# A change to a kernel

A Trainium2 kernel in Tile. Each change is traced through the code before it is run; then its result is given, and at the end why.

## The inputs

From the reference program:

~~~python
D_MODEL = 1024
BATCH = 1
SEQ = 256
DEPTH = 2
HEAD_DIM = 64
D_MIX = D_MODEL
GROUP_W = D_MIX // 4
N_HEADS_A = GROUP_W // HEAD_DIM
N_HEADS_B = GROUP_W // HEAD_DIM
N_GROUPS_C = 4
N_GROUPS_D = 4
MOBA_BLOCK = 256
MOBA_TOPK = 3
QBLOCK = 128
ROPE_THETA = 500000.0
ROPE_DIM = HEAD_DIM // 4
SGU_CHUNK = 128
POOL_WINDOWS = (2, 4, 8, 16)
D_FF = 2816
CONV_WIDTH = 3
DN_ALPHA = (2 * DEPTH) ** 0.25
DN_BETA = (8 * DEPTH) ** -0.25
LN_EPS = 1e-5
IN_SIZES = (GROUP_W, GROUP_W, GROUP_W, GROUP_W, GROUP_W, GROUP_W, N_HEADS_B, GROUP_W, GROUP_W, GROUP_W)
IN_SPLITS = tuple(int(s) for s in np.cumsum(IN_SIZES)[:-1])
N_IN = int(sum(IN_SIZES))
CHUNK = 64
DN_HEADS = 8
DN_DK = 128
DN_DV = 128
DN_WIDTH = DN_HEADS * DN_DK
CONV_K = 4
SA_HEADS = 8
SA_HD = 128
SA_WIDTH = SA_HEADS * SA_HD
IDX_HEADS = 8
IDX_HD = 64
TOPK_MAX = 256
Q_BLOCK = 128
XA_HEADS = 4
XA_HD = 256
XA_WIDTH = XA_HEADS * XA_HD
N_MEM = 256
ROPE_DIV = 4
D_FF_2 = ((8 * D_MODEL // 3 + 255) // 256) * 256
def setup_inputs(seed=0):
    out = dict(first_inputs(seed))
    for name, value in second_inputs(seed + 1).items():
        if name != "x":
            out[name + "_2"] = value
    return out
def setup_inputs(seed=0):
    import zlib
    import numpy as np
    out = dict(_drawn_inputs(seed))
    spreads = {}
    factors = {'b_forget': 33.104,
     'sgu_ln_g': 3.576,
     'sgu_ln_b': 5.495,
     'norm_mem_2': 8.0,
     'dn_norm_2': 14.483,
     'norm_final_2': 8.074,
     'norm_ffn_2': 5.857}
    for name, (base, spread) in spreads.items():
        noise = np.random.default_rng([zlib.crc32(name.encode()), seed]).standard_normal(out[name].shape)
        drawn = base * np.exp(spread * noise) if base else spread * noise
        out[name] = __import__('jax').numpy.asarray(drawn.astype(out[name].dtype))
    for name, factor in factors.items():
        out[name] = (out[name] * factor).astype(out[name].dtype)
    return out
~~~

## The kernel

This version passes the check below. Parts that the changes do not touch are left out, as marked.

~~~python
import math
from collections import deque
from contextlib import ExitStack
import numpy as np
import concourse.bass as bass
import concourse.tile as tile
from concourse import mybir
from concourse._compat import with_exitstack
F32 = mybir.dt.float32
F32R = mybir.dt.float32r
I32 = mybir.dt.int32
AF = mybir.ActivationFunctionType
ALU = mybir.AluOpType
AX = mybir.AxisListType.X
PSUM = bass.MemoryType.PSUM
DRAM = bass.MemoryType.DRAM
L = 2
D = 1024
S = 256
KT = 8
DFF = 2816
NEG = -1e30
ALPHA = (2 * L) ** 0.25
THETA = 500000.0
DQ, DK, DV, DZ, DB, DA = 0, 1024, 2048, 3072, 4096, 4104
SQ, SK, SV, IQ, IK, IW, XQ, GL = 4112, 5136, 6160, 7184, 7696, 7760, 7768, 8792
def _host_consts():
# ... lines 28 to 46 left out
    for lev in range(2):
        b = np.arange(64) // (16 << lev)
        lm[:, lev, :] = np.tile((b[:, None] // 2 == b[None, :] // 2) & (b[:, None] < b[None, :]), (2, 1))
# ... lines 50 to 58 left out
_C = {}
_o = 0
for _n, _w in (("tri", 128), ("cmask", 256), ("mnegt", 128), ("adm", 256), ("rope", 64), ("invs", 24), ("blk", 8)):
    _C[_n] = (_o, _o + _w)
    _o += _w
CW = _o
NS = 60
NHL = 2
NRAW = 3
CHAIN, SLACK = -1, 0.2
LOG = None
NAMES = None
class Fut:
    def __init__(self):
        self.at = None
        self.val = None
class Proc:
    def __init__(self, gen, prio, seq):
        self.gen, self.prio, self.seq = gen, prio, seq
        self.queue = deque()
        self.cond = None
        self.last = 0.0
        self.done = False
class Order:
    LAT = 0.2
    def __init__(self):
        self.clock = {"pe": 0.0, "act": 0.0, "dve": 0.0}
        self.now = self.dma = 0.0
        self.table = None
        self.ready = {}
        self.psum = set()
        self.procs = []
        self.seq = 0
        self.tok = {}
        self.new_bank = None
        self.cur = None
    def spawn(self, gen, prio=1):
        def go():
            self.seq += 1
            self.procs.append(Proc(gen, prio, self.seq))
        self.later(go)
    def later(self, fn):
        if self.cur is None:
            fn()
        else:
            self.cur.queue.append((None, 0.0, (), (), fn))
    def op(self, eng, cost, reads, writes, fn):
        self.cur.queue.append((eng, cost, reads, writes, fn))
    def set(self, f, val=True, extra=0.0):
        p = self.cur
        def go():
            f.at, f.val = max(p.last, self.now) + self.LAT + extra, val
        self.later(go)
    def give(self, name, n=1, extra=0.0):
        p = self.cur
        def go():
            self.tok[name].extend([max(p.last, self.now) + self.LAT + extra] * n)
        self.later(go)
    def t_of(self, key):
        return self.ready.get(key, 1e18)
    def when(self, c):
        if c is None:
            return 0.0
        if isinstance(c, (int, float)):
            return c
        if isinstance(c, Fut):
            return c.at
        if isinstance(c, tuple) and c and isinstance(c[0], str):
            have = self.tok[c[0]]
            if len(have) < c[1]:
                return None
            have.sort()
# ... lines 131 to 133 left out
        if isinstance(c, (list, tuple)):
            m = 0.0
            for x in c:
                w = self.when(x)
                if w is None:
                    return None
                m = max(m, w)
            return m
        return self.ready.get(c.tensor.name)
    def resume(self, p):
        c, val = p.cond, None
        if isinstance(c, tuple) and c and isinstance(c[0], str):
            have = self.tok[c[0]]
            have.sort()
            del have[:c[1]]
# ... lines 149 to 153 left out
        try:
            p.cond = p.gen.send(val)
        except StopIteration:
            p.done = True
        self.cur = None
    def run(self):
        while self.procs:
            live = sorted(self.procs, key=lambda q: (q.prio() if callable(q.prio) else q.prio, q.seq))
            nxt, moved = None, False
            for p in live:
                while p.queue and p.queue[0][0] is None:
                    p.queue.popleft()[4]()
                    moved = True
                if not p.queue:
                    if p.done:
                        self.procs.remove(p)
                        moved = True
                        continue
                    w = self.when(p.cond)
                    if w is None:
                        continue
                    if w <= self.now:
                        self.resume(p)
                        moved = True
                        break
                    nxt = w if nxt is None else min(nxt, w)
            if moved:
                continue
            best = {}
            for p in live:
                if not p.queue:
                    continue
                eng, cost, reads, writes, fn = p.queue[0]
                s = max([self.clock[eng], self.now] + [self.t_of(k) for k in reads])
                if eng not in best or s < best[eng][0] - (SLACK if best[eng][2] < 0 else 1e-9):
                    best[eng] = (s, p, p.prio() if callable(p.prio) else p.prio)
            pick = min(best.values(), key=lambda b: b[0], default=None)
            if pick is not None and pick[0] > 1e17:
                pick = None
            if pick is None or (nxt is not None and nxt < pick[0]):
                if nxt is None:
                    raise RuntimeError("stuck: " + str([(p.gen.__qualname__, p.cond) for p in live]) + str({k: len(v) for k, v in self.tok.items()}))
                self.now = nxt
                continue
            s, p, _ = pick
            eng, cost, reads, writes, fn = p.queue.popleft()
            self.now = s
            if callable(cost):
                cost = cost()
            if eng == "pe" and LOG is not None and s > self.clock[eng] + 0.3:
                LOG.append((self.clock[eng], s, p.gen.__qualname__.split(".")[-1], "",
                            [(q.gen.__qualname__.split(".")[-1], str(q.cond)[:60], q.queue[0][0] if q.queue else None) for q in live if q.prio == 9]))
            end = s + cost
            self.clock[eng] = end
            p.last = max(p.last, end)
            for k in writes:
                self.ready[k] = max(self.ready.get(k, 0.0), end + self.LAT)
            r = fn()
            if NAMES is not None:
                NAMES[getattr(getattr(r, "ins", r), "name", None)] = (p.gen.__qualname__.split(".")[-1], round(s, 2), round(end, 2))
TABLES = {AF.Exp: "e", AF.Ln: "l", AF.Sigmoid: "s", AF.Silu: "u", AF.Gelu: "g", AF.Sin: "n"}
def _size(ap):
    n = 1
    for s in ap.shape[1:]:
        n *= s
    return n
class Eng:
    def __init__(self, o, eng, kind):
        self._o, self._e, self._k = o, eng, kind
    def __getattr__(self, name):
        f = getattr(self._e, name)
        o, kind = self._o, self._k
        def call(out, *a, rkeys=None, wkeys=None, **k):
            ins = [x for x in list(a) + [v for q, v in k.items() if q != "accum_out"] if hasattr(x, "tensor")]
            n = _size(out)
            if name in ("tensor_reduce", "bn_stats", "max"):
                n = _size(ins[0])
            ps = out.tensor.name in o.psum or any(x.tensor.name in o.psum for x in ins)
            reads = rkeys if rkeys is not None else [x.tensor.name for x in ins]
            writes = wkeys if wkeys is not None else [out.tensor.name]
            if k.get("accum_out") is not None:
                writes = writes + [k["accum_out"].tensor.name]
            if kind == "V":
                rate = 1.92e3 if name in ("tensor_copy", "tensor_scalar") and not ps else 0.96e3
                ptr = sum(hasattr(x, "tensor") for x in a[1:3]) if name == "tensor_scalar" else \
                    int(name == "scalar_tensor_tensor" and hasattr(a[1], "tensor"))
                o.op("dve", 0.069 + 0.04 * ptr + n / rate * (8 if name == "reciprocal" else 1), reads, writes, lambda: f(out, *a, **k))
            else:
                base = (0.052 if ps else 0.094) + n / 1.2e3
                base += 0.09 * (hasattr(k.get("bias"), "tensor") + (k.get("accum_out") is not None)) + 0.05 * hasattr(k.get("scale"), "tensor")
                tb = TABLES.get(a[1]) if name == "activation" else None
                def cost():
                    if tb and tb != o.table:
                        o.table = tb
                        return base + 1.28
                    return base
                o.op("act", cost, reads, writes, lambda: f(out, *a, **k))
        return call
class Ten:
    def __init__(self, o, eng):
        self._o, self._e = o, eng
    def matmul(self, out, lhsT, rhs, start, stop, dep=True):
        n = _size(rhs)
        if lhsT.dtype == F32:
            c = max(4.15 * n, 256) / (2.4e3 if lhsT.shape[-1] > 64 else 4.8e3)
        else:
            c = 0.002 + n / 2.4e3 if n >= 256 else 0.21
        self._o.op("pe", c, [lhsT.tensor.name, rhs.tensor.name] if dep else (), [out.tensor.name],
                   lambda: self._e.matmul(out, lhsT, rhs, start=start, stop=stop))
    def transpose(self, out, in_, ident):
        self._o.op("pe", 0.109, [in_.tensor.name], [out.tensor.name], lambda: self._e.transpose(out, in_, ident))
@with_exitstack
def stack_kernel(ctx: ExitStack, tc: tile.TileContext, A: dict, out: bass.AP, dbg=None):
    nc = tc.nc
    o = Order()
    V, SC, PE, GP = Eng(o, nc.vector, "V"), Eng(o, nc.scalar, "S"), Ten(o, nc.tensor), nc.gpsimd
    def pool(name, bufs, **k):
        return ctx.enter_context(tc.tile_pool(name=name, bufs=bufs, **k))
    const = pool("const", 1)
    wraw = pool("wraw", NRAW)
    wsp = pool("wsp", NHL)
    ps = pool("ps", 8, space=PSUM)
    dram = pool("dram", 1, space=DRAM)
    s2 = pool("s2", NS)
    small = pool("small", 2)
    ctx.enter_context(tc.manual_schedule())
    def show(name, t, ap):
        if dbg is not None and name in dbg:
            store(dbg[name][:, t], ap)
    def bank():
        t_ = ps.tile([128, 512], F32, tag="ps", name="ps")
        o.psum.add(t_.tensor.name)
        return t_
    o.new_bank = bank
    o.tok = {"ps": [0.0] * 8, "s2": [0.0] * NS, "raw": [0.0] * NRAW, "hl": [0.0] * NHL}
    ONE = ("ps", 1)
    def slot(shape, name, dt=F32):
        return s2.tile(shape, dt, tag="s2", name=name)
    def S2(n):
        return ("s2", n)
    def r32(ap):
        return ap.bitcast(F32)
    def load(eng, dst, src, us=3.0):
        key = dst.tensor.name
        def go():
            eng.dma_start(dst, src)
            o.ready[key] = max(o.ready.get(key, 0.0), o.now + us)
        o.later(go)
    def store(dst, src):
        o.later(lambda: nc.sync.dma_start(dst, src))
    ident = const.tile([128, 128], F32, name="ident")
    load(nc.sync, ident, A["c_id"])
    xres = [const.tile([128, D], F32, name=f"xres{t}") for t in range(2)]
    load(nc.sync, xres[0], A["x"][0, 0:128, :], 4.0)
    cst = const.tile([128, CW], F32, name="cst")
    C = {n: cst[:, a:b] for n, (a, b) in _C.items()}
    tri, cmask, mnegt, adm, blk = C["tri"], C["cmask"], C["mnegt"], C["adm"], C["blk"]
    lm = const.tile([128, 2, 64], I32, name="lm")
    pcols = {}
    row = [0]
    spans = []
    def pack(name, ap, per):
        n = 1
        for d in ap.shape:
            n *= d
        flat = bass.AP(tensor=ap.tensor, offset=ap.offset, ap=[[128, n // 128], [1, 128]])
        for i in range(n // 128 // per):
            pcols[f"{name}{i}"] = row[0] + i * per
        spans.append((row[0], flat))
        row[0] += n // 128
    pack("pscale", A["pool_scale"], 2)
# ... lines 325 to 335 left out
    pcol = const.tile([128, nslot, 128], F32, name="pcol")
    pcolf = pcol.rearrange("p a b -> p (a b)")
    def pc(name, i, n=1):
        a = pcols[name] + i
        return pcolf[:, a:a + n]
    def bcast(ap1, n, offset=0):
        return bass.AP(tensor=ap1.tensor, offset=ap1.offset + offset, ap=[[0, 128], [1, n]])
    def small_bc(name, ap1, n):
        t_ = const.tile([128, n], F32, name=name)
        load(GP, t_, bcast(ap1, n))
        return t_
    one = const.tile([128, 1], F32, name="one")
# ... lines 348 to 378 left out
    def rsqrt(y, v, n):
        t_ = small.tile([128, n], F32, tag=f"rs{n}", name="rs")
        V.tensor_scalar(t_.bitcast(I32), v.bitcast(I32), 1, None, op0=ALU.logical_shift_right)
        V.tensor_scalar(y.bitcast(I32), t_.bitcast(I32), -1.0, float(0x5F3759DF), op0=ALU.mult, op1=ALU.add)
        for _ in range(3):
            V.tensor_tensor(t_, y, y, op=ALU.mult)
            V.scalar_tensor_tensor(t_, t_, -0.5, v, op0=ALU.mult, op1=ALU.mult)
            V.scalar_tensor_tensor(y, t_, 1.5, y, op0=ALU.add, op1=ALU.mult)
    def rsqrt1(y, v, scale, eps):
        vs = small.tile([128, 4], F32, tag="rsv", name="rsv")
        t_ = small.tile([128, 1], F32, tag="rs1", name="rs")
        V.tensor_scalar(vs[:, 0:1], v, scale, eps, op0=ALU.mult, op1=ALU.add)
        V.tensor_scalar(t_.bitcast(I32), vs[:, 0:1].bitcast(I32), 1, None, op0=ALU.logical_shift_right)
        for i, c in enumerate((64.0, 16.0, 4.0)):
            V.tensor_scalar(vs[:, i + 1:i + 2], vs[:, 0:1], c, None, op0=ALU.mult)
        V.tensor_scalar(y.bitcast(I32), t_.bitcast(I32), -1.0, float(0x5F3759DF - 3 * 2 ** 23 - 2 ** 31), op0=ALU.mult, op1=ALU.add)
        for i in range(3):
            V.scalar_tensor_tensor(t_, y, vs[:, i + 1:i + 2], y, op0=ALU.mult, op1=ALU.mult)
            V.scalar_tensor_tensor(y, t_, -3.0, y, op0=ALU.add, op1=ALU.mult)
    def log1pexp(dst, x_, n):
        a = small.tile([128, n], F32, tag=f"lp_a{n}", name="lp_a")
        u = small.tile([128, n], F32, tag=f"lp_u{n}", name="lp_u")
        d = small.tile([128, n], F32, tag=f"lp_d{n}", name="lp_d")
        m = small.tile([128, n], F32, tag=f"lp_m{n}", name="lp_m")
# ... lines 403 to 415 left out
        V.tensor_tensor(dst, u, m, op=ALU.add)
    def split(hi, lo, src):
        SC.copy(hi, src)
        V.tensor_tensor(lo, src, r32(hi), op=ALU.subtract)
    stream = []
    weights = []
    class W:
        def __init__(self, parts, kt, n, whole=False):
            self.parts, self.kt, self.n, self.whole = parts, kt, n, whole
            self.raw, self.got = Fut(), Fut()
            weights.append(self)
    def wcols(ap, n=256):
        return W([(ap, 0, n)], KT, n)
    def wrows(ap):
        return W([(ap, 0, D)], 2, D)
    def loader():
        for i, w in enumerate(weights):
            yield ("raw", 1)
            if i == 1:
                load(nc.sync, xres[1], A["x"][0, 128:256, :], 8.0)
            if i == 2:
                load(nc.sync, cst, A["c_f32"], 13.0)
            w.t_raw = wraw.tile([128, w.kt, w.n], F32, tag="raw", name="raw")
            for ap, a, n in w.parts:
                nc.sync.dma_start(w.t_raw[:, :, a:a + n], ap.rearrange("(k p) n -> p k n", p=128))
            o.dma = max(o.dma, o.now) + w.kt * w.n * 512 / 358e3
            w.raw.at = o.dma + 2.0
    def spent(w):
        o.give("raw" if w.whole else "hl")
    class Split:
        def __init__(self):
            self.at = {"hi": 0, "lo": 0}
        def prio(self, which):
            return lambda: -0.5 if self.at[which] <= state["used"] + 1 else 0.7
        def run(self, which):
            for i, w in enumerate(weights):
                self.at[which] = i
                if w.whole:
                    if which == "hi":
                        yield w.raw
                        w.cuts = [(0, w.t_raw.tensor.name + "/w")]
                        o.ready[w.cuts[0][1]] = w.raw.at
                    continue
                if which == "hi":
                    yield w.raw
                    yield ("hl", 1)
                    w.hi = wsp.tile([128, w.kt, w.n], F32R, tag="hi", name="whi")
                    w.lo = wsp.tile([128, w.kt, w.n], F32R, tag="lo", name="wlo")
                    w.name = w.hi.tensor.name
                    w.got.at = 0.0
                else:
                    yield w.got
                st = max(1, 512 // w.n)
                cuts = [(k, slice(0, w.n)) for k in range(0, w.kt, st)] if w.n <= 512 else \
                    [(k, slice(c, c + 512)) for k in range(w.kt) for c in range(0, w.n, 512)]
                w.cuts = [(k, f"{w.name}/{j}") for j, (k, c) in enumerate(cuts)]
                for j, (k, c) in enumerate(cuts):
                    ks_ = slice(k, min(k + st, w.kt))
                    key = f"{w.name}/{j}"
                    if which == "hi":
                        SC.copy(w.hi[:, ks_, c], w.t_raw[:, ks_, c], rkeys=[], wkeys=[key + "h"])
                    else:
                        V.tensor_tensor(w.lo[:, ks_, c], w.t_raw[:, ks_, c], r32(w.hi[:, ks_, c]), op=ALU.subtract,
                                        rkeys=[key + "h"], wkeys=[key])
                if which == "lo":
                    o.give("raw")
    def sub(pair, k, ts=slice(None)):
        hi, lo = pair
        return hi[k // 2][:, k % 2, ts], lo[k // 2][:, k % 2, ts]
    def prod3(p, ah, al, bh, bl, first, last):
        PE.matmul(p, ah, bh, start=first, stop=False, dep=False)
        PE.matmul(p, ah, bl, start=False, stop=False, dep=False)
        PE.matmul(p, al, bh, start=False, stop=last, dep=False)
    class X:
        def __init__(self):
            self.f = [Fut(), Fut()]
            self.pair = None
        def new(self, name):
            self.pair = ([slot([128, 2, S], name + "h", F32R) for _ in range(4)],
                         [slot([128, 2, S], name + "l", F32R) for _ in range(4)])
            return self
    def upto(w, k):
        def f():
            t_ = 0.0
            for k0, key in getattr(w, "cuts", [(0, "")]):
                if k0 < k:
                    if key not in o.ready:
                        return None
                    t_ = max(t_, o.ready[key])
            return t_
        return f
    def using(w):
        def go():
            state["used"] = weights.index(w)
        o.later(go)
# ... lines 511 to 529 left out
    def half_tm(p, t, w, x):
        for k0 in range(0, KT, 4):
            yield upto(w, k0 + 4)
            for k in range(k0, k0 + 4):
                if w.whole:
                    PE.matmul(p, x.whole[k // 2][:, k % 2, t * 128:t * 128 + 128], w.t_raw[:, k, :], start=k == 0, stop=k == KT - 1, dep=False)
                    continue
                xh, xl = sub(x.pair, k, slice(t * 128, t * 128 + 128))
                prod3(p, xh, xl, w.hi[:, k, :], w.lo[:, k, :], k == 0, k == KT - 1)
# ... lines 539 to 551 left out
    def run_tm_wide(w, x, cb):
        ps_ = []
        using(w)
        for t in range(2):
            p = yield ONE
            yield x.f[t]
            yield from half_tm(p[:, :w.n], t, w, x)
            ps_.append(p)
        spent(w)
        o.spawn(cb(ps_), 0)
    class KAcc:
        def __init__(self, n):
            self.n, self.i, self.acc = n, 0, None
            self.f = [Fut(), Fut()]
    def run_k(ks, chunks):
# ... lines 567 to 571 left out
        for t in range(2):
# ... lines 573 to 587 left out
            if base + len(chunks) == ks.n:
                o.set(ks.f[t])
    def add(gen):
        stream.append(gen)
    def run_stream():
        for g in stream:
            yield from g
    def call(fn):
        fn()
        return
        yield
    def turn(src):
        yield [src]
        p = yield ONE
        p = p.rearrange("p (f t) -> p f t", f=2)
        for f in range(2):
            for t in range(2):
                PE.transpose(p[:, f, t * 128:t * 128 + 128], src[:, t, f * 128:f * 128 + 128], ident)
        yield [p]
        return p
# ... lines 608 to 638 left out
    def square_sum(dst, src):
        ss = small.tile([128, 2], F32, tag="ss", name="ss")
        for h in range(2):
            SC.activation(dst[h], src[h], AF.Square, accum_out=ss[:, h:h + 1])
        return ss
    def rms(rs, ss):
        s1 = small.tile([128, 1], F32, tag="ss1", name="ss1")
        yield [ss]
        V.tensor_tensor(s1, ss[:, 0:1], ss[:, 1:2], op=ALU.add)
        rsqrt1(rs, s1, 1.0 / D, 1e-6)
        yield [rs]
    def rms_scale(dst, src):
        rs = small.tile([128, 1], F32, tag="rstd", name="rstd")
        yield from rms(rs, square_sum(dst, src))
        SC.activation(dst[0], src[0], AF.Copy, scale=rs)
        V.tensor_scalar(dst[1], src[1], rs, None, op0=ALU.mult)
    def halves(t):
        return [xres[t][:, h * 512:h * 512 + 512] for h in range(2)]
    mnT_d = [dram.tile([128, 2, S], F32, name=f"mnT{q}") for q in range(4)]
# ... lines 658 to 701 left out
    def prep(l):
        x = X()
        mx.update(l=l, x=x)
        add(call(lambda: o.spawn(mem_x(l, x), 3)))
    def drop():
        mx["l"] = None
        add(call(lambda: o.give("s2", 4)))
    gr_d = [dram.tile([2, 8, 128], F32, name=f"gr{l}") for l in range(L)]
    cr_d = [dram.tile([4, S], F32, name=f"cr{l}") for l in range(L)]
    mkv_d = [[dram.tile([128, 2, 2, 256], F32, name=f"mkv{l}{h}") for h in range(4)] for l in range(L)]
# ... lines 712 to 716 left out
            def put(p, l=l, u=u):
                yield S2(1)
                yield [p]
                st = slot([128, 2, 256], "mst")
                SC.copy(st, p)
                o.give("ps")
                store(mkv_d[l][u % 4][:, u // 4], st)
                o.give("s2", 1, 2.0)
# ... lines 725 to 733 left out
    rope2 = const.tile([128, 2, 96], F32, name="rope2")
    def rope_tables():
# ... lines 736 to 746 left out
        def parts(x_, k):
            o_, left = [], x_
            for _ in range(k):
                e = math.floor(math.log2(left))
                q = 2.0 ** (e - 5)
                c_ = math.floor(left / q) * q
                o_.append(c_)
                left -= c_
            return o_
        TWO_PI = 2 * math.pi
# ... lines 757 to 779 left out
    def rope(x_, tab, nh, half):
        rd = 2 * half
        a = small.tile([128, 2, nh, rd], F32, tag=f"ra{nh * rd}", name="ra")
        b = small.tile([128, 2, nh, rd], F32, tag=f"rb{nh * rd}", name="rb")
        def tb(lo, hi):
            return tab[:, :, None, lo:hi].to_broadcast([128, 2, nh, hi - lo])
        V.tensor_tensor(a, x_[:, :, :, :rd], tb(0, rd), op=ALU.mult)
        V.tensor_tensor(b[:, :, :, :half], x_[:, :, :, half:rd], tb(rd, rd + half), op=ALU.mult)
        V.tensor_tensor(b[:, :, :, half:], x_[:, :, :, :half], tb(rd + half, 2 * rd), op=ALU.mult)
        V.tensor_tensor(x_[:, :, :, :rd], a, b, op=ALU.add)
    def acq(n):
        yield S2(n)
    def hold(f, own=True):
        def cb(p):
            if own:
                yield S2(1)
            yield [p]
            t_ = slot([128, 2, 256], "hold")
            SC.copy(t_, p)
            o.give("ps")
            o.set(f, t_)
        return cb
# ... lines 802 to 817 left out
    def attn2(scores, addm, scale, v_of, put):
        Pt = [slot([128, 2, 128], "P0"), slot([128, 2, 256], "P1")]
        for t in range(2):
            kw = 128 * (t + 1)
            P_ = Pt[t]
            nm = small.tile([128, 2], F32, tag="nm", name="nm", bufs=4)
            sm = small.tile([128, 2], F32, tag="sm", name="sm", bufs=4)
# ... lines 825 to 853 left out
    def layer_norm(ks, g, b, l, x, name):
        yield S2(8)
        gb = []
        for ap in (A[g][l], A[b][l]):
            for h in range(2):
                t_ = slot([128, 512], "lngb")
                load(GP, t_, bcast(ap, 512, h * 512))
                gb.append(t_)
        if x is not None:
            yield ks.f[0]
            yield S2(8)
            x.new("xT")
        left = [0, 1]
        def part(t):
# ... lines 868 to 871 left out
            st = small.tile([128, 4], F32, tag="lst", name="lst")
            mn = small.tile([128, 2], F32, tag="mn", name="mn")
            rs = small.tile([128, 1], F32, tag="rstd", name="rstd")
            for h in range(2):
                V.scalar_tensor_tensor(s_[h], xres[t][:, h * 512:h * 512 + 512], ALPHA, ks.acc[t][h], op0=ALU.mult, op1=ALU.add,
                                       accum_out=st[:, h:h + 1])
            o.give("ps", 2)
# ... lines 879 to 884 left out
            rsqrt1(rs, mn[:, 1:2], 1.0 / D, 1e-5)
            if x is None:
                for h in range(2):
                    V.scalar_tensor_tensor(s_[h], s_[h], mn[:, 0:1], gb[h], op0=ALU.add, op1=ALU.mult)
                    V.scalar_tensor_tensor(halves(t)[h], s_[h], rs, gb[2 + h], op0=ALU.mult, op1=ALU.add)
                o.give("s2")
                end(t)
                return
            nb = small.tile([128, 1], F32, tag="nb", name="nb")
# ... lines 894 to 898 left out
            yield from to_fm(x, s_, t, pc(f"{g}{l}", 0, 8), pc(f"{b}{l}", 0, 8), tmp)
            o.give("s2", 1)
        def keep(t, s_):
            yield x.f[t]
            for h in range(2):
                V.tensor_tensor(s_[h], s_[h], gb[h], op=ALU.mult)
                V.tensor_tensor(halves(t)[h], s_[h], gb[2 + h], op=ALU.add)
            end(t)
        def end(t):
            show(name, t, xres[t])
            o.set(f_x[name][t])
            left.remove(t)
            o.give("s2", 2 if left else 6)
        for t in range(2):
            o.spawn(part(t), CHAIN)
    f_x = {}
    def norm_in(fprev, gain, x):
        yield fprev[0]
        yield S2(12)
        x.new("hT")
        def part(t):
            yield fprev[t]
            xn = [slot([128, 512], "xn") for _ in range(2)]
            yield from rms_scale(xn, halves(t))
            yield from to_fm(x, xn, t, pc(gain, 0, 8))
            o.give("s2", 2)
        for t in range(2):
            o.spawn(part(t), CHAIN)
    def residual(ks, f, name):
        for t in range(2):
            yield ks.f[t]
            for h in range(2):
                c = slice(h * 512, h * 512 + 512)
                V.tensor_tensor(xres[t][:, c], xres[t][:, c], ks.acc[t][h], op=ALU.add)
            o.give("ps", 2)
            o.set(f[t])
            show(name, t, xres[t])
    def first_block(l, xT, x_next):
        win = A["w_in"][l]
        pw = small.tile([128, 2, 64], F32, tag="pw", name="pw", bufs=2)
        spill = small.tile([128, 4, 16], F32, tag="spill", name="spill", bufs=1)
        yT = [Fut() for _ in range(4)]
        def new_y():
            return slot([128, 2, S], "yh", F32R), slot([128, 2, S], "yl", F32R)
        def small_attn(fq, fk, fv, addm, q, nfree):
            qT = yield fq
# ... lines 945 to 948 left out
            for par in range(2):
# ... lines 950 to 954 left out
                def scores(p, i, t, kw):
                    PE.matmul(p, qT[r, i, t * 128:t * 128 + 128], kT[r, i, :kw], start=True, stop=True)
                def put(i):
                    return yp[r, i, :]
                    yield
                def am(t):
                    if add_:
                        return add_[t]
                    m = cmask[:, 128:256] if t == 0 else cmask
                    return m[:, None, :].to_broadcast([128, 2, 128 * (t + 1)])
                yield from attn2(scores, am, 0.125, lambda k, i: v_[:, k, (2 * i + par) * 64:(2 * i + par) * 64 + 64], put)
                yield [yp]
                split(y[0][r], y[1][r], yp[r])
                o.give("ps")
                o.give("s2", 4 + (2 if addm else 0))
# ... lines 970 to 973 left out
        def b_v(ps_):
# ... lines 975 to 977 left out
            fl = small.tile([128, 2, 4], F32, tag="fl", name="fl", bufs=1)
# ... lines 979 to 983 left out
            lp = small.tile([128, 8], F32, tag="lpo", name="lpo", bufs=1)
            flf = fl.rearrange("p t h -> p (t h)")
            yield from log1pexp(lp, flf, 8)
            lf = small.tile([128, 2, 4], F32, tag="lf", name="lf", bufs=1)
            lff = lf.rearrange("p t h -> p (t h)")
            V.scalar_tensor_tensor(lff, flf, 0.0, lp, op0=ALU.min, op1=ALU.subtract)
            nlf = small.tile([128, 2, 4], F32, tag="nlf", name="nlf", bufs=1)
# ... lines 991 to 1000 left out
            cr = small.tile([4, S], F32, tag="cr", name="cr", bufs=1)
            SC.copy(cr, p[:4, 128:384])
            cq = small.tile([128, 2, 4], F32, tag="cqs", name="cqs", bufs=1)
# ... lines 1004 to 1006 left out
            yield [cr]
            store(cr_d[l], cr)
            o.set(f_gate, extra=2.5)
        f_gate = Fut()
# ... lines 1011 to 1056 left out
        def c_v(p):
# ... lines 1058 to 1064 left out
            m8 = small.tile([128, 8], F32, tag="m8", name="m8", bufs=1)
            v8 = small.tile([128, 8], F32, tag="v8", name="v8", bufs=1)
            r8 = small.tile([128, 8], F32, tag="r8", name="r8", bufs=1)
# ... lines 1068 to 1105 left out
        def bands():
            yield S2(2)
            band = slot([128, 4, 128], "band")
            load(GP, band, A["c_band"][0:128])
            band1 = slot([128, 4, 128], "band1")
            load(GP, band1, A["c_band"][128:256])
            load(GP, spill, A["c_spill"])
            load(GP, pw, A["pool_w"][l].rearrange("(a b) c d -> (b c) a d", b=2))
            o.set(f_band, (band, band1))
# ... lines 1115 to 1171 left out
        def conv3(i, s_):
            def cb(p):
# ... lines 1174 to 1197 left out
                h = slot([128, 2, S], "hh", F32R), slot([128, 2, S], "hl", F32R)
                split(h[0], h[1], g)
                o.give("s2", 2)
                o.set(hs[i], h)
            return cb
        def down(*ii):
            add(run_k(ks2, [(wrows(wdn[i * 256:i * 256 + 256, :]), hs[i]) for i in ii]))
        for i in range(11):
# ... lines 1206 to 1211 left out
            if i >= 2:
                down(i - 2)
            if l == 0 and i == 4:
                add(call(lambda: o.spawn(rope_tables(), 4)))
        add(call(lambda: o.give("s2", 8)))
# ... lines 1217 to 1222 left out
    def mix_in(l, f_in):
        add(call(lambda: o.spawn(norm_in(f_in, f"nmix{l}", mixT[l]), CHAIN)))
    mixT = [X() for _ in range(L)]
    def second_block(l, f_out):
        hT = mixT[l]
        win = A["w_in_2"][l]
        nt = small.tile([128, 2, 88], F32, tag="nt", name="nt", bufs=1)
        beta = small.tile([128, 2, 8], F32, tag="beta", name="beta", bufs=1)
        ga = small.tile([128, 2, 8], F32, tag="ga", name="ga", bufs=1)
        gc = small.tile([128, 2, 8], F32, tag="gc", name="gc", bufs=1)
        egl = small.tile([128, 8], F32, tag="egl", name="egl", bufs=1)
        eg1 = small.tile([128, 8], F32, tag="eg1", name="eg1", bufs=1)
        f_nt, f_g, f_z = Fut(), Fut(), Fut()
        def narrow(p):
# ... lines 1237 to 1254 left out
            lp = small.tile([128, 16], F32, tag="lpo2", name="lpo2", bufs=1)
# ... lines 1256 to 1258 left out
            ea = small.tile([128, 8], F32, tag="ea", name="ea", bufs=1)
# ... lines 1260 to 1270 left out
            gr = small.tile([16, 128], F32, tag="gr", name="gr", bufs=1)
            SC.copy(gr, p[:16, 32:160])
            yield [gr]
            store(gr_d[l].rearrange("t h i -> (t h) i"), gr)
            V.tensor_copy(gc.rearrange("p t h -> p (t h)"), p[:, 0:16])
            V.tensor_tensor(egl, p[:, 16:24], gc[:, 0, :], op=ALU.subtract)
# ... lines 1277 to 1283 left out
        def index():
            yield f_nt
            iw = small.tile([128, 2, 8], F32, tag="iw", name="iw", bufs=1)
            V.tensor_scalar(iw, nt[:, :, 80:88], float(8 ** -0.5 * 64 ** -0.5), None, op0=ALU.mult)
            ik = small.tile([128, 2, 2, 64], F32, tag="ik", name="ik", bufs=1)
            ikT = small.tile([128, S], F32, tag="ikT", name="ikT", bufs=1)
# ... lines 1290 to 1294 left out
            for t in range(2):
                PE.transpose(p[:, t * 128:t * 128 + 128], ik[:, t].rearrange("p a d -> p (a d)"), ident)
            yield [p]
            SC.copy(ikT, p[:, 0:256])
            o.give("ps")
            iqT = []
            for u in range(2):
                iqT.append((yield fiq[u]))
            yield [ikT]
            order = (0, 2, 4, 6, 1, 3, 5, 7)
            scs = [slot([128, 256], "sc")[:, :128 * (t + 1)] for t in range(2)]
            wks = [slot([128, 256], "wk")[:, :128 * (t + 1)] for t in range(2)]
            for t in range(2):
                kw = 128 * (t + 1)
                per = 512 // kw
                sc = scs[t]
                for h0 in range(0, 8, per):
                    p = yield ONE
                    p = p.rearrange("p (h k) -> p h k", k=kw)
                    for h in range(per):
                        hh = order[h0 + h]
                        r = slice((hh % 2) * 64, (hh % 2) * 64 + 64)
                        PE.matmul(p[:, h, :], iqT[hh // 4][r, (hh // 2) % 2, t * 128:t * 128 + 128], ikT[r, :kw], start=True, stop=True)
# ... lines 1318 to 1322 left out
                    for h in range(per):
                        base = (adm[:, 128:256] if t == 0 else adm) if h0 + h == 0 else sc
                        V.scalar_tensor_tensor(sc, rl[:, h, :], iw[:, t, order[h0 + h]:order[h0 + h] + 1], base, op0=ALU.mult, op1=ALU.add)
            o.give("s2", 4)
            for r_ in range(8):
                for t in range(2):
                    m8 = small.tile([128, 8], F32, tag="mx8", name="mx8")
# ... lines 1330 to 1339 left out
        def conv4(col, dst, f):
            def cb(p):
                yield S2(1)
                d = dst()
                if not isinstance(d, list):
                    d = yield from d
                yield [p]
# ... lines 1347 to 1360 left out
        def delta(g, fk, fq, fv, fz):
# ... lines 1362 to 1364 left out
            def kq_alloc():
                if "kq" not in st:
                    st["kq"] = [slot([128, 2, S], "kq") for _ in range(2)]
                return st["kq"]
            def dst(a):
                def f():
                    kq = kq_alloc()
                    return [kq[h][:, a, :] for h in range(2)]
                return f
            def mm4(p, lhs, rhs):
                for t in range(2):
                    for h in range(2):
                        PE.matmul(p[:, t, h, :], lhs(t, h), rhs(t, h), start=True, stop=True)
            def bk():
                p = yield ONE
                return p.rearrange("p (t h i) -> p t h i", t=2, h=2)
            def proc():
# ... lines 1382 to 1387 left out
                ssq = small.tile([128, 2, 2, 2], F32, tag="ssq", name="ssq", bufs=4)
                ktm = slot([128, 2, 128], "ktm")
                for a in range(2):
# ... lines 1391 to 1395 left out
                    for t in range(2):
                        for h in range(2):
                            junk = small.tile([128, 128], F32, tag="junk", name="junk")
# ... lines 1399 to 1405 left out
                rk = small.tile([128, 2, 2, 2], F32, tag="rk", name="rk", bufs=4)
                rsqrt(rk.rearrange("p a t h -> p (a t h)"), ssf, 8)
                nk = small.tile([128, 2, 2], F32, tag="nk", name="nk", bufs=4)
                V.tensor_tensor(nk, ssq[:, 0], rk[:, 0], op=ALU.mult)
                sneg = small.tile([128, 2, 2], F32, tag="sneg", name="sneg", bufs=4)
                V.scalar_tensor_tensor(sneg, rk[:, 0], -1.0, rk[:, 0], op0=ALU.mult, op1=ALU.mult)
                V.tensor_tensor(sneg, sneg, beta[:, :, hs], op=ALU.mult)
                ksc = small.tile([128, 2], F32, tag="ksc", name="ksc", bufs=4)
# ... lines 1414 to 1424 left out
                PA = [slot([128, 2, 2, 128], "PA") for _ in range(2)]
                Q = slot([128, 2, 2, 128], "Q")
                Qf = Q.rearrange("p t h i -> p (t h) i")
                W_ = slot([128, 2, 2, 128], "W")
# ... lines 1429 to 1465 left out
                def bk64():
                    p = yield ONE
                    return p[:, :256].rearrange("p (n c) -> p n c", c=64)
                def mm64(p, lhs, rhs, pairs):
                    for n in range(4):
                        for r, to in pairs:
                            PE.matmul(p[to, n, :], lhs(n, r), rhs(n, r), start=True, stop=True)
                def An(n, r, c):
                    return PA[n // 2][r, n % 2, 0, c]
# ... lines 1475 to 1503 left out
                R = yield st["f_R"]
                z_ = yield fz
                yield [Q]
                def mm2(lhs, rhs):
                    p = yield ONE
                    p = p.rearrange("p (h i) -> p h i", i=128)[:, :2]
                    for h in range(2):
                        PE.matmul(p[:, h, :], lhs(h), rhs(h), start=True, stop=True)
                    yield [p]
                    return p
                od = slot([128, 2, 2, 128], "od")
                XS = V1
# ... lines 1516 to 1545 left out
                so = small.tile([128, 2, 2], F32, tag="so", name="so")
                for t in range(2):
                    for h in range(2):
                        junk = small.tile([128, 128], F32, tag="junk", name="junk")
                        SC.activation(junk, od[:, t, h, :], AF.Square, accum_out=so[:, t, h:h + 1])
                yield [so]
                rq = small.tile([128, 2, 2], F32, tag="rq", name="rq")
                V.tensor_scalar(rq, rk[:, 1], -(128 ** -0.5), None, op0=ALU.mult)
                v4 = small.tile([128, 2, 2], F32, tag="vo8", name="vo8")
# ... lines 1555 to 1557 left out
                ro = small.tile([128, 2, 2], F32, tag="ro", name="ro")
# ... lines 1559 to 1576 left out
            def vals():
# ... lines 1578 to 1580 left out
                R = slot([128, 2, 2, 128], "R")
# ... lines 1582 to 1592 left out
            def vdst():
                yield S2(1)
                st["vf"] = slot([128, 2, S], "vf")
                return [st["vf"][:, i, :] for i in range(2)]
            def gate_z(p):
                yield [p]
                z_ = slot([128, 2, 2, 128], "zs")
                SC.activation(z_, p.rearrange("p t (h d) -> p t h d", h=2), AF.Silu)
                o.give("ps")
                yield [z_]
                zf = z_.rearrange("p t h d -> p (t h) d")
                V.tensor_tensor(zf, zf, dnn[:, None, l * 128:l * 128 + 128].to_broadcast([128, 4, 128]), op=ALU.mult)
                o.set(fz, z_)
            st["f_nk"], st["f_R"] = Fut(), Fut()
            return dst, vdst, gate_z, proc, vals
        def delta_units(g):
            fk, fq, fv, fz = Fut(), Fut(), Fut(), Fut()
            dst, vdst, gate_z, proc, vals = delta(g, fk, fq, fv, fz)
            add(call(lambda: (o.spawn(proc(), 1 + g * 0.1), o.spawn(vals(), 1 + g * 0.1))))
            for base, d, f in ((DK, dst(0), fk), (DQ, dst(1), fq), (DV, vdst, fv)):
                c0 = base + g * 256
                add(run_fm(wcols(win[:, c0:c0 + 256]), hT, conv4(c0, d, f)))
            c0 = DZ + g * 256
            add(run_tm([wcols(win[:, c0:c0 + 256])], hT, [gate_z]))
# ... lines 1617 to 1626 left out
            def put(i):
                return op_[:, i, :]
                yield
            def scores(p, i, t, kw):
                PE.matmul(p, qT[:, i, t * 128:t * 128 + 128], kT[:, i, :kw], start=True, stop=True)
# ... lines 1632 to 1642 left out
        def sel_units(g):
            fk, fq, fv = Fut(), Fut(), Fut()
            for base, f in ((SK, fk), (SQ, fq)):
                c0 = base + g * 256
                add(run_tm([wcols(win[:, c0:c0 + 256])], hT, [roped(f, rope2[:, :, 0:64], 2, 16, False)]))
            c0 = SV + g * 256
            add(run_tm([wcols(win[:, c0:c0 + 256])], hT, [hold(fv, False)]))
            add(call(lambda: o.spawn(sel(g, fk, fq, fv), 0.5)))
# ... lines 1651 to 1653 left out
        def mematt(h, fq):
# ... lines 1655 to 1666 left out
            nm = small.tile([128, 2], F32, tag="nm2", name="nm2")
            sm = small.tile([128, 2], F32, tag="sm2", name="sm2")
# ... lines 1669 to 1680 left out
            PT = xq
# ... lines 1682 to 1697 left out
        def branch(i, ox, fs, first, f_m=None):
            for u in range(4):
                fg = Fut()
                def gate(p, u=u, fg=fg):
                    yield S2(1)
                    yield [p]
                    gt = slot([128, 2, S], "gt")
                    for f in range(2):
                        SC.activation(gt[:, f, :], p[:, f, :], AF.Sigmoid, bias=pc(f"bg{3 * l + i}", 2 * u + f))
                    o.give("ps")
                    o.set(fg, gt)
                def merge(p, u=u, fg=fg):
# ... lines 1710 to 1721 left out
                    if f_m:
                        yield S2(2)
                        m_ = slot([128, 2, S], "mh", F32R), slot([128, 2, S], "ml", F32R)
                        split(m_[0], m_[1], mg[u])
                        o.give("s2", 1)
                        o.set(f_m[u], m_)
# ... lines 1728 to 1730 left out
                add(run_fm(wcols(A["w_branch_2"][l, i, :, u * 256:u * 256 + 256]), ox, merge))
                if f_m and u >= 1:
                    if u < 3:
                        add(run_k(ks, [(wrows(A["w_out_2"][l, (u - 1) * 256:u * 256, :]), f_m[u - 1])]))
# ... lines 1735 to 1776 left out
        def act_g(i):
            def cb(p):
                yield S2(1)
                yield [p]
                c_ = slot([128, 2, S], "cv")
                SC.activation(c_, p, AF.Silu)
                o.give("ps")
                acts[i] = c_
            return cb
        def act_u(i):
            def cb(p):
# ... lines 1788 to 1795 left out
                h = slot([128, 2, S], "hh", F32R), slot([128, 2, S], "hl", F32R)
                split(h[0], h[1], src)
                if i == 0:
                    o.give("ps")
# ... lines 1800 to 1802 left out
        def down(*ii):
            add(run_k(ks2, [(wrows(wfo[i * 256:i * 256 + 256, :]), hs[i]) for i in ii]))
        for i in range(11):
# ... lines 1806 to 1812 left out
            if i >= 2:
                down(i - 2)
            if l == 0 and i == 8:
                prep(1)
        add(call(lambda: o.give("s2", 8)))
# ... lines 1818 to 1826 left out
    def start():
        yield S2(8)
        xT0.new("xT")
        yield [ident]
        for t in range(2):
            yield xres[t:t + 1]
            yield from to_fm(xT0, halves(t), t)
    def finish(f):
# ... lines 1835 to 1838 left out
        def part(t):
# ... lines 1840 to 1845 left out
            rs = small.tile([128, 1], F32, tag="rstd", name="rstd")
# ... lines 1847 to 1849 left out
            for h in range(2):
                yield [xn[h]]
                store(out[0, t * 128:t * 128 + 128, h * 512:h * 512 + 512], xn[h])
        for t in range(2):
            o.spawn(part(t), CHAIN)
# ... lines 1855 to 1859 left out
    second_block(0, f_mid)
    second_block(1, f_end)
    o.spawn(loader(), -2)
    o.spawn(start(), -1)
    sp_ = Split()
    o.spawn(sp_.run("hi"), sp_.prio("hi"))
    o.spawn(sp_.run("lo"), sp_.prio("lo"))
    o.spawn(run_stream(), 9)
    o.run()
    if dbg is not None:
        print("modelled", o.now, {k: len(v) for k, v in o.tok.items()})
FILL = (3, 2, 2, 2, 2, 3, 1)
PLAN = [("d", 0), ("x", 0), ("d", 1), ("s", 0), ("d", 2), ("s", 1), ("x", 1), ("d", 3), ("s", 2), ("x", 2), ("s", 3), ("x", 3)]
_INS = ['x', 'w_in', 'b_forget', 'sgu_ln_g', 'sgu_ln_b', 'sgu_w', 'sgu_b', 'pool_w', 'pool_scale', 'w_o', 'ln1_g', 'ln1_b',
        'w_up', 'conv_w', 'conv_b', 'w_down', 'ln2_g', 'ln2_b', 'mem_2', 'positions_2', 'norm_mix_2', 'norm_mem_2',
        'w_in_2', 'b_gate_2', 'conv_w_2', 'a_log_2', 'dt_bias_2', 'dn_norm_2', 'w_mem_kv_2', 'w_branch_2', 'w_out_2',
        'norm_ffn_2', 'w_ffn_in_2', 'w_ffn_out_2', 'norm_final_2']
_OUTS = [((1, 256, 1024), 'float32')]
def kernel(**inputs):
    import concourse.bacc as _bacc
# ... lines 1880 to 1884 left out
    for name, a in given.items():
        key = f"in_{name}_dram"
        arrays[key] = a
        aps[name] = nc.dram_tensor(key, a.shape, mybir.dt.from_np(a.dtype), kind="ExternalInput").ap()
    shape, dtype = _OUTS[0]
    out = nc.dram_tensor("out_0_dram", shape, mybir.dt.from_np(np.dtype(dtype)), kind="ExternalOutput").ap()
    with tile.TileContext(nc) as tc:
        stack_kernel(tc, aps, out)
    r = _run(nc, [arrays], core_ids=[0])
    return r.results[0]["out_0_dram"]
~~~

## The check

Each version is built for the chip and then run in the instruction-level simulator with its race detector on. The run must end, and the outputs must be finite and agree with the reference within bounds. A version can fail by a data race, a semaphore race, a deadlock, NaN or inf, wrong values, a read of memory that it has not written, or a refusal by the build. The simulator fills memory that was never written with NaN and refuses most reads of bytes that still belong to an earlier tile. Tile gives a tile its slot at its first write; tiles of one tag take their slots in the order in which the code first writes them, while other ready work may be reordered; a deadlock over slots is found when the kernel is built.

## Change 1, to the kernel above

~~~diff
--- before.py
+++ after.py
@@ -1301,7 +1301,7 @@
             for u in range(2):
                 iqT.append((yield fiq[u]))
             yield [ikT]
-            order = (0, 2, 4, 6, 1, 3, 5, 7)
+            order = (0, 1, 2, 3, 4, 5, 6, 7)
             scs = [slot([128, 256], "sc")[:, :128 * (t + 1)] for t in range(2)]
             wks = [slot([128, 256], "wk")[:, :128 * (t + 1)] for t in range(2)]
             for t in range(2):
~~~

### Trace

1. The diff has one hunk, in `index()`. The tuple `order` goes from `(0, 2, 4, 6, 1, 3, 5, 7)` to `(0, 1, 2, 3, 4, 5, 6, 7)`. It indexes the head `hh` in the matmul loop and the column of `iw` in the accumulate loop. Buffers touched: `iqT[0..1]`, `ikT`, the "ps" bank `p`, `rl`, `sc`. No tag, shape, token count or pool size changes.

2. Head to data mapping. `hh = order[h0 + h]` picks `iqT[hh // 4]`, middle index `(hh // 2) % 2`, rows `(hh % 2) * 64`. For hh = 0 to 7 this gives (tile 0, 0, rows 0), (0, 0, 64), (0, 1, 0), (0, 1, 64), (1, 0, 0), (1, 0, 64), (1, 1, 0), (1, 1, 64). All eight are still visited once, so no head is lost or doubled.

3. Does the weight still match its score? The score for position h goes to `p[:, h, :]`, and the sum reads `rl[:, h, :]` with `iw[:, t, order[h0 + h]:order[h0 + h] + 1]`. Both sides use the same `order`. The lines that produce `rl` (1318 to 1322) are left out, so whether they name a head cannot be seen. The first term still takes `adm` by `h0 + h == 0`, which counts positions and not heads. The sum keeps its eight terms in another order, so only fp32 rounding moves.

4. Are rows 64 to 127 of `ikT` written? `PE.transpose(p[:, t * 128:...], ik[:, t].rearrange("p a d -> p (a d)"), ident)` writes all 128 partitions and `SC.copy(ikT, p[:, 0:256])` copies them. Odd heads used these rows before too. Both operands share the slice `r`, so their partitions agree.

5. Bank contents, t = 0: `kw = 128`, `per = 512 // 128 = 4`. Trip h0 = 0 before the change holds heads 0, 2, 4, 6, with r = 0:64 four times; trip h0 = 4 holds 1, 3, 5, 7, with r = 64:128 four times. After it, h0 = 0 holds 0, 1, 2, 3, with r = 0:64, 64:128, 0:64, 64:128, and h0 = 4 repeats that pattern.

6. Bank contents, t = 1: `kw = 256`, `per = 2`. Before, the trips h0 = 0, 2, 4, 6 hold (0, 2), (4, 6), (1, 3), (5, 7), one row half each. After, they hold (0, 1), (2, 3), (4, 5), (6, 7), and every pair mixes rows 0:64 with rows 64:128.

7. What does a mixed bank mean for TensorE? Each matmul has K = 64, so its operand start partition, 0 or 64, sets its row tile. Its output `p[:, h, :]` covers all 128 partitions of one 2 KiB bank (4 × 128 × 4 or 2 × 256 × 4 bytes). The Trainium skill's PSUM page says that different row tiles cannot access one bank at the same time, that software must keep them apart, and that two such writes into one bank × quadrant were measured to raise `PSUM_COLLISION`, at four or more fp32 columns per matmul. Here there are 128 or 256 columns and all four quadrants are shared.

8. Does something order the two writes? Between head 0 and head 1 in the loop stands only `PE.matmul(p[:, h, :], ...)` followed by the next one, with disjoint columns and no wait. Both are on one engine, and Tile gives two TensorE instructions queue order only. `o.op` in `Order` merely fixes issue order. The Trainium skill's TensorE page describes matmuls on distinct row groups as running concurrently, starting about 4 ns apart; finishing in program order does not keep their writes apart. The suspicion of step 7 therefore stands.

9. Do flags add a fault? Every matmul has `start=True, stop=True`; clearing the bank's bits harms nothing because no group accumulates across matmuls, and data bytes are kept. Disjoint columns mean no overwriting.

10. Other users of row halves: `small_attn` fixes `par` outside `scores`, so `r` is one half for each call. `mm64` takes `for r, to in pairs`, whose pairs are in left-out lines; it also selects output partitions by `to`, unlike this loop, which writes all partitions from both halves.

11. Tokens: each bank is still taken by `yield ONE`, with two trips for t = 0 and four for t = 1, as before. No wait changes, so no hang follows. Shapes and dtypes are untouched, so no new build refusal is visible.

12. Weighing: rounding drift in `sc` could in principle touch the selection, but it is small. The firm fault is the adjacent unsynchronised matmuls from row tiles 0 and 64 into one bank, in all six banks of each layer. The forecast is a PSUM bank conflict reported as a race; the doubt is whether the detector models row-tile concurrency for these fp32 matmuls.

Verdict before the run: it fails with a data race (chance of passing: 14 in 100).

### Result

The version failed with a data race.

~~~text
PsumBankConflict: PSUM bank conflict (core 0): PE WRITE(ps_7661) and the earlier PE WRITE(ps_7661) both use PSUM bank 0, partitions 0-31, and nothing orders them: the earlier instruction is PE instruction #4418 and engine PE is only synchronized with PE instructions through #4408. PSUM collision: two Tensor Engine matmuls from different row tiles (stationary operands at SBUF partitions 0 and 64, tiling mode 64x128) write the same PSUM bank quadrant (partitions 0-127 and 0-127) without ordering. The PE array runs different row tiles of one tiling mode concurrently; on trn2 this is NRT error 1004 (PSUM_COLLISION) at 4 or more fp32 columns per matmul and silently wrong sums at 1-2 columns.
Prior Instruction I-7662 :  PE Matmult wait:S[Activation_49]>=755 out=[dt.float32@ps_7661_set:[[512, 128], [1, 128]]] in=[dt.float32@ikT_7585_set:[[256, 64], [1, 128]], dt.float32@rpT_7501_set:[[512, 64], [1, 128]]] start_tensor_calc=True stop_tensor_calc=True tile_size=(64, 128) tile_position=(0, 0) 
Current Instruction I-7664 :  PE Matmult out=[dt.float32@ps_7661_set+128:[[512, 128], [1, 128]]] in=[dt.float32@ikT_7585_set+16384:[[256, 64], [1, 128]], dt.float32@rpT_7501_set+32768:[[512, 64], [1, 128]]] start_tensor_calc=True stop_tensor_calc=True tile_size=(64, 128) tile_position=(64, 0) 
~~~

## Trying a fix

Steps 5 to 8 already found this: `ps_7661` is the t = 0 bank, and I-7664 (operand rows from 64) follows PE #4418 (I-7662, rows from 0) with PE known only through #4408. This repair gives each bank one row half while the sum keeps ascending heads.

~~~diff
--- before.py
+++ after.py
@@ -1310,8 +1310,10 @@
                 sc = scs[t]
                 for h0 in range(0, 8, per):
+                    half_ = (h0 // per) % 2
+                    g0 = h0 - half_ * per
                     p = yield ONE
                     p = p.rearrange("p (h k) -> p h k", k=kw)
                     for h in range(per):
-                        hh = order[h0 + h]
+                        hh = order[g0 + 2 * h + half_]
                         r = slice((hh % 2) * 64, (hh % 2) * 64 + 64)
                         PE.matmul(p[:, h, :], iqT[hh // 4][r, (hh // 2) % 2, t * 128:t * 128 + 128], ikT[r, :kw], start=True, stop=True)
@@ -1321,7 +1323,11 @@
                     o.give("ps")
                     yield [rl]
-                    for h in range(per):
-                        base = (adm[:, 128:256] if t == 0 else adm) if h0 + h == 0 else sc
-                        V.scalar_tensor_tensor(sc, rl[:, h, :], iw[:, t, order[h0 + h]:order[h0 + h] + 1], base, op0=ALU.mult, op1=ALU.add)
+                    if half_ == 0:
+                        rl_even = rl
+                        continue
+                    for h in range(2 * per):
+                        base = (adm[:, 128:256] if t == 0 else adm) if g0 + h == 0 else sc
+                        src = rl if h % 2 else rl_even
+                        V.scalar_tensor_tensor(sc, src[:, h // 2, :], iw[:, t, order[g0 + h]:order[g0 + h] + 1], base, op0=ALU.mult, op1=ALU.add)
             o.give("s2", 4)
             for r_ in range(8):
~~~

Banks now hold 0, 2, 4, 6 and 1, 3, 5, 7 for t = 0, and (0, 2), (1, 3), (4, 6), (5, 7) for t = 1, so no bank mixes row tiles. The sum still runs from head 0 to head 7. The new need is two live `rl` tiles. Their allocation is left out; it likely takes the two buffers of `small`, and a single buffer would deadlock at build. Bank tokens and tile shapes stay as they were. Chance of passing: 85 in 100.

The patched version passed the check.

The check reports no bank conflict any more, and by the patched loop each bank that it fills comes from one row half; the patched version was not run on a chip. The patch cures the fault and keeps the sum from head 0 to head 7. It gives up ascending issue of the matmuls, and each even-head trip's sums wait for the odd-head trip. That `rl` takes two buffers of `small` was a guess at left-out lines; the pass shows only that two tiles can be live. No other place to mend shows in the printed lines.

## Why change 1 failed

The deciding rule is that two row tiles of one tiling mode run concurrently and may not write one bank quadrant unordered. It stands in the Trainium skill's PSUM page and in the message.

Before the change, the even heads came first in `order`, so each trip of the `h0` loop filled its bank from one row half, and `yield ONE` took a bank for each trip. A chip would be harmed: the skill page gives error 1004 at four or more columns, as measured on trn2; the failing version was not run on a chip.

The trace in hindsight. Steps 5 to 8 decided it. Recounted: two trips at t = 0 and four at t = 1, six banks per call of `index()`; eight heads, each visited once under the old order, the changed one and the patched version's. The result settles the doubt in step 12: the detector does model row-tile concurrency for these fp32 matmuls. Step 3 left the lines that make `rl` open, and step 10 the pairs of `mm64`; the failure depends on neither. Step 12's remark on rounding in `sc` was not tested alone, but the patched version sums in the changed order and its outputs stayed within the bounds.

To carry over. When a change reorders matmuls that share a PSUM bank, list each one's operand start partition: any two from different row tiles of one tiling mode, with nothing ordering them, must not write the same bank quadrant, even at disjoint columns.
